# A change to a kernel

A Trainium2 kernel in raw Bass. Each change is traced through the code before it is run; then its result is given, and at the end why.

## The inputs

From the reference program:

~~~python
D_MODEL = 1024
BATCH = 1
SEQ = 256
DEPTH = 2
N_META = 16
EPS = 1e-6
SSD_D_INNER = 2 * D_MODEL
SSD_HEAD_DIM = 64
SSD_HEADS = SSD_D_INNER // SSD_HEAD_DIM
SSD_GROUPS = 8
SSD_HPG = SSD_HEADS // SSD_GROUPS
SSD_STATE = 128
SSD_CONV = 4
SSD_CHUNK = 128
SSD_CONV_DIM = SSD_D_INNER + 2 * SSD_GROUPS * SSD_STATE
SSD_IN_DIM = SSD_D_INNER + SSD_CONV_DIM + SSD_HEADS
MLA_HEADS = 16
MLA_NOPE = 64
MLA_ROPE = 32
MLA_V = 64
MLA_QK = MLA_NOPE + MLA_ROPE
MLA_Q_RANK = 384
MLA_KV_RANK = 256
MLA_IN_DIM = MLA_Q_RANK + MLA_KV_RANK + MLA_ROPE
ROPE_THETA = 10000.0
ATTN_BLOCK = 128
D_FF = 4 * D_MODEL
N_SSD_LAYERS = (DEPTH + 1) // 2
N_MLA_LAYERS = DEPTH // 2
N_MEM = 256
RMS_EPS = 1e-6
N_SUBNORMS = 6
ML_HEADS = 4
ML_QK_DIM = D_MODEL // 2 // ML_HEADS
ML_V_DIM = D_MODEL // ML_HEADS
ML_CHUNK = 64
ML_GATE_CAP = 15.0
ML_IN_WIDTH = 2 * ML_HEADS * ML_QK_DIM + 2 * D_MODEL + 2 * ML_HEADS
SB_HEADS = 16
SB_HEAD_DIM = D_MODEL // SB_HEADS
SB_BLOCK = 128
XA_HEADS = 4
def setup_inputs(seed=0):
    out = dict(first_inputs(seed))
    for name, value in second_inputs(seed + 1).items():
        if name != "x":
            out[name + "_2"] = value
    return out
def setup_inputs(seed=0):
    import zlib
    import numpy as np
    out = dict(_drawn_inputs(seed))
    spreads = {}
    factors = {'ssd_norm': 2.672,
     'mla_q_a_norm': 8.0,
     'mla_kv_a_norm': 8.0,
     'mla_q_norm': 8.0,
     'mla_k_norm': 8.0,
     'mem_norm_gain_2': 28.159,
     'ml_head_gain_2': 51.136,
     'norm_gains_2': 4.818}
    for name, (base, spread) in spreads.items():
        noise = np.random.default_rng([zlib.crc32(name.encode()), seed]).standard_normal(out[name].shape)
        drawn = base * np.exp(spread * noise) if base else spread * noise
        out[name] = __import__('jax').numpy.asarray(drawn.astype(out[name].dtype))
    for name, factor in factors.items():
        out[name] = (out[name] * factor).astype(out[name].dtype)
    return out
~~~

## The kernel

This version passes the check below. Parts that the changes do not touch are left out, as marked.

~~~python
from contextlib import ExitStack
import concourse.bass as bass
from concourse import mybir
ALU = mybir.AluOpType
ACT = mybir.ActivationFunctionType
AX = mybir.AxisListType
F32 = mybir.dt.float32
F32R = mybir.dt.float32r
T1 = 272
T2 = 256
NMETA = 16
TILES = [(0, 16), (16, 128), (144, 128)]
# ... lines 13 to 18 left out
for _n, _w in [("eps", 1), ("one", 1), ("lnmix", 16), ("ones", 128), ("ident", 128), ("tri", 128), ("convw", 128),
# ... lines 20 to 29 left out
KC = {
    "dt": 8, "ssd": 8, "ssdo": 8, "up0": 8, "down0": 8, "up1": 8, "down1": 8,
    "mlain": 8, "wqb": 3, "wk": 2, "wv": 8, "mlao": 8,
    "gate": 8, "mlin": 8, "mlo": 8, "sbqkv": 8, "sbo": 8,
    "xq0": 8, "xkv0": 8, "xo0": 8, "xq1": 8, "xkv1": 8, "xo1": 8, "gu0": 8, "gu1": 8,
# ... lines 35 to 40 left out
def make_plan():
# ... lines 42 to 61 left out
    p += [("gate", 0, 0)] + [("mlin", 0, m) for m in range(24)]
    p += xkv[0][0:6] + out("mlo", xkv[0][6:14])
    p += [("xq0", 0, m) for m in range(8)] + xkv[0][14:16] + out("xo0", xkv[1][0:5])
    p += ffn(0) + xkv[1][5:10]
    p += [("sbqkv", 0, m) for m in range(24)] + xkv[1][10:14] + out("sbo", xkv[1][14:16])
    p += [("xq1", 0, m) for m in range(8)] + out("xo1", [])
    p += ffn(1)
    return p
PLAN = make_plan()
AT = {b: i for i, b in enumerate(PLAN)}
MEMBANK = {("xkv0", 8): 3, ("xkv0", 9): 4, ("xkv0", 10): 5, ("xkv0", 11): 6, ("xkv0", 12): 3, ("xkv0", 13): 4,
         ("xkv1", 8): 3, ("xkv1", 9): 4, ("xkv1", 14): 3, ("xkv1", 15): 4}
NORMS = {"mix0": ("lnmix", 0, 0, T1), "mlp0": ("lnmlp", 0, 0, T1), "mla": ("lnmix", 1, 0, T1),
# ... lines 75 to 81 stand in the diff
    def __call__(self, *event):
        self.n += 1
        if isinstance(event[0], tuple) and len(event) == 1:
            event = event[0]
        assert self.count.setdefault(event, self.n) == self.n, event
        return self.sem, 1
    def __getitem__(self, event):
        event = event if isinstance(event, tuple) else (event,)
        return self.sem, self.count.get(event, 0)
class Nothing:
    def then_inc(self, sem, n):
        return self
class Queue:
    def __init__(self, eng):
        self.eng, self.seen, self.i, self.fed, self.tab, self.root = eng, {}, 0, 0, "", None
    def wait_ge(self, sem, n):
        if self.eng is None:
            return
        assert n >= 1, sem.name
        if self.seen.get(sem.name, 0) < n:
# ... lines 102 to 112 left out
    def activation(self, o, i, f, scale=1.0, bias=0.0, accum=None):
        if self.eng is None:
            return Nothing()
        if accum is None:
# ... lines 117 to 125 left out
    def ts(self, o, a, s1, op0, s2=None, op1=None):
        if self.eng is None:
            return Nothing()
        if op1 is None:
            return self.eng.tensor_scalar(o, a, s1, None, op0)
        return self.eng.tensor_scalar(o, a, s1, s2, op0, op1)
    def stt(self, o, a, s, b, op0, op1):
        if self.eng is None:
            return Nothing()
        return self.eng.scalar_tensor_tensor(out=o, in0=a, scalar=s, in1=b, op0=op0, op1=op1)
# ... lines 136 to 151 left out
def build_program(nc, cpack, xin, memin, W, out):
    with ExitStack() as ctx:
# ... lines 154 to 162 left out
        def cc(name, i=0, w=None, p0=0, p1=128):
            a, full = COLS[name]
            return cp[p0:p1, a + i:a + i + (full - i if w is None else w)]
# ... lines 166 to 179 left out
        banks = [ctx.enter_context(nc.psum_tensor(f"pb{i}", [128, 512], F32)) for i in range(8)]
        SUMS = banks[7]
        RST, RPO, RR2, RKV, RG0, RG1 = range(6)
        def row(n, T):
            return Rbuf[:, n, 0:T]
# ... lines 185 to 203 left out
        use = sig("block_done")
# ... lines 205 to 207 left out
        lnr, rough, nw, rms = sig("ln_of_sum"), sig("rms_rough"), sig("newton_step"), sig("rms_done")
        ah, al = sig("as_high"), sig("as_low")
        xpd, xpp = sig("x_added_dve"), sig("x_added_pool")
# ... lines 211 to 232 left out
        def bank_of(i):
# ... lines 234 to 236 left out
            return banks[3 if name == "mlao" and m == 3 else MEMBANK.get((name, m), i % 3)]
# ... lines 238 to 241 left out
        def pe_bank_free(q, i):
# ... lines 243 to 259 left out
            elif i > AT["mlin", 0, 23]:
                q.wait_ge(*evicted(max(j for j in range(i - 12, i) if bank_of(j) is bank_of(i))))
# ... lines 262 to 268 left out
        def pe_chunks(q, i, T, xs, k0, k1):
            o = bank_of(i)[:, 0:T]
            kc = KC[PLAN[i][0]]
            for k in range(k0, k1):
                xh, xl, ready = xs[k]
                wh = WH[:, i % NWS, k * 128:(k + 1) * 128]
                wl = WL[:, i % NWS, k * 128:(k + 1) * 128]
                q.wait_ge(*ready)
# ... lines 277 to 289 left out
        def hn_chunks(key):
            T = NORMS[key][3]
# ... lines 292 to 294 left out
        def pe_product(q, key, k, T, free):
            paired = key in PAIRED
            last = 4 if paired else 7
            if paired and k < 3:
                slot, ready = 2 * k, pair[key, k]
            else:
                slot = k + 3 if paired else k
                ready = square[key, slot]
            if k == 0 and free:
                q.wait_ge(*free)
            q.wait_ge(*ready)
            t = q.matmul(SUMS[:, 0:T], cc("ones"), SQ[:, slot, 0:T], k == 0, k == last)
            if k == last:
# ... lines 308 to 320 stand in the diff
                q.wait_ge(*square[key, c])
                q.tt(SQ[:, c - 1, 0:T], SQ[:, c - 1, 0:T], SQ[:, c, 0:T], ALU.add).then_inc(*pair(key, c // 2))
        def act_square(q, key, c, a, T, ready):
            q.wait_ge(*ready)
            q.activation(SQ[:, c, 0:T], a, ACT.Square).then_inc(*square(key, c))
        def act_table(q, key, r, T, D, free=None, eps=None):
            q.table(LOGS)
            q.wait_ge(*summed[key])
            if free:
                q.wait_ge(*free)
            q.activation(r, SUMS[0:r.shape[0], 0:T], ACT.Ln, 1.0 / D,
# ... lines 332 to 338 stand in the diff
                q.wait_ge(*rms[q.root])
            q.root = key
            q.stt(w, ss, eps * D, r, ALU.add, ALU.mult).then_inc(*nw(key, 0))
# ... lines 342 to 348 stand in the diff
            q.wait_ge(*ready)
            if free:
                q.wait_ge(*free)
            q.activation(HNH[:, c, 0:T] if d is None else d, x, ACT.Copy, cc(gname, gi * 8 + c, 1)).then_inc(*high(key, c))
            act_square(q, key, c, x, T, ready)
        def dve_norm(q, key, c, h=None, d=None):
            gname, gi, t0, T = NORMS[key]
            if h is None:
                h, d = HNH[:, c, 0:T], HNL[:, c, 0:T]
            q.wait_ge(*high[key, c])
            q.stt(d, X[:, c, t0:t0 + T], cc(gname, gi * 8 + c, 1), h.bitcast(F32), ALU.mult, ALU.subtract).then_inc(*hn(key, c))
        def act_part(q, tag, c, dst, src, free, *ready, scale=1.0):
            for w in ready:
# ... lines 362 to 433 left out
        def pe_prepare(q, g, i):
# ... lines 435 to 438 left out
            if p is None:
# ... lines 440 to 450 left out
            if p is not None:
# ... lines 452 to 457 left out
        def pe_apply(q, g, i):
# ... lines 459 to 462 left out
            if p is not None:
# ... lines 464 to 483 left out
        def pe_group_sums(q, key, s, T, free):
            q.wait_ge(*free)
            for c in range(2):
                q.wait_ge(*square[key, c])
                t = q.matmul(SUMS[:, 0:T], cc("ones"), SQ[:, 2 * s + c, 0:T], c == 0, c == 1)
            t.then_inc(*summed(key))
        def pe_ssd_core(q, g, k):
# ... lines 491 to 501 left out
            elif k == 11:
                pe_group_sums(q, ("ssd", g), g % 2, T1, rms["ssd", g - 1] if g else rms["mix0"])
        def pe_ssd(q):
# ... lines 505 to 534 left out
            for m in range(8):
# ... lines 536 to 539 left out
                pe_feed(q, "mlp0", m, T1, rms["ssd", 7])
# ... lines 541 to 573 left out
        def act_prepare(q, g, i):
# ... lines 575 to 590 left out
            if p is not None:
# ... lines 592 to 597 left out
        def act_ssd_core(q, g, k):
# ... lines 599 to 616 left out
            elif k == 11:
                act_table(q, key, row(RG0 + s, T1), T1, 256, vrow[g - 2, 1] if g > 1 else None)
# ... lines 619 to 636 left out
        def act_ssd(q):
# ... lines 638 to 642 left out
            act_table(q, "mix0", row(RST, T1), T1, 1024)
# ... lines 644 to 673 left out
            for m in range(8):
                i, b = act_block(q, "ssdo", 1, m, T1)
                act_norm(q, "mlp0", m, evd[i], use[AT["ssd", 0, 47]])
        def dve_dt(q, b):
            d = [dtT[0:32, k, :] for k in range(6)]
            q.wait_ge(*use[0])
            q.wait_ge(*rms["mix0"])
            q.tt(d[0], b[0:32, :], row(RST, T1)[0:32, :], ALU.mult).then_inc(*evd(0))
            q.wait_ge(*dta["1+e"])
            q.stt(d[4], d[3], -1.0, d[1], ALU.add, ALU.subtract).then_inc(*dtd("error"))
            q.wait_ge(*dta["ln"])
            q.tt(d[5], d[5], d[2], ALU.add).then_inc(*dtd("softplus"))
# ... lines 686 to 694 left out
        def dve_dt_core(q, k):
            b = banks[3]
            if k == 0:
                q.wait_ge(*dtd["adt"])
                for i, (o, L) in enumerate(TILES):
                    q.scan(dtT[0:32, 3, o:o + L], cc("ones", 0, L, 0, 32), dtT[0:32, 5, o:o + L], 0.0, ALU.mult,
                           ALU.add).then_inc(*acd("scanned", i))
# ... lines 702 to 710 left out
        def dve_prepare(q, g, i):
# ... lines 712 to 715 left out
            if p is not None:
# ... lines 717 to 719 left out
            if p is not None:
# ... lines 721 to 738 left out
        def dve_take(q, g, i):
            o, L, z = ssd_tile(g, i)
            G, y = G6[:, g % 3], YB[:, g % 2]
            if i == 1:
# ... lines 743 to 750 left out
                q.tt(STA[:, 1, :], STA[:, 1, :], banks[6][:, 0:256], ALU.add).then_inc(*sta1(g))
# ... lines 752 to 755 left out
            for c in range(2):
                t = q.stt(y[:, c, o:o + L], G[:, c, o:o + L], cc("ssdd", 2 * g + c, 1),
                          banks[5][:, 128 * c:128 * c + L], ALU.mult, ALU.add)
            t.then_inc(*ytake(g, i))
        def dve_ssd_core(q, g, k):
# ... lines 761 to 776 left out
            elif k == 8:
# ... lines 778 to 780 left out
                q.stt(y[:, :, :], y[:, :, :], 0.5, G6[:, g % 3, 4:6, :], ALU.mult, ALU.mult).then_inc(*gated(g))
            elif k == 12:
                dve_newton(q, key, row(RG0 + s, T1), SUMS[:, 0:T1], 256, rough[key])
            elif k == 13:
                q.wait_ge(*rms[key])
                if g:
                    q.wait_ge(*al["ssd", 2 * g - 1])
                for c in range(2):
                    q.tt(TMP[:, 6 + c, 0:T1], y[:, c, :], row(RG0 + s, T1), ALU.mult).then_inc(*vrow(g, c))
                for c in range(2):
                    q.wait_ge(*ah["ssd", 2 * g + c])
                    q.stt(ASL[:, 2 * g + c, 0:T1], TMP[:, 6 + c, 0:T1], cc("ssdn", 2 * g + c, 1),
                          ASH[:, 2 * g + c, 0:T1].bitcast(F32), ALU.mult, ALU.subtract).then_inc(*al("ssd", 2 * g + c))
        def dve_silu(q, n):
# ... lines 795 to 798 left out
            q.stt(G6[:, n // 6 % 3, n % 6, :], TMP[:, 3 + n % 2, 0:T1], 1.0, v, ALU.add, ALU.mult).then_inc(*silu(n))
        def dve_taps(q, n):
            if n % 6 < 4:
                q.wait_ge(*ident[n])
                for k in range(3):
# ... lines 804 to 806 left out
                    q.stt(v, ssd_source(n)[:, 0:T1 - 3 + k], cc("convw", 32 * k + ssd_channel(n), 1), v, ALU.mult,
                          ALU.add).then_inc(*tap(n, k))
        def dve_normed(q, c):
            q.wait_ge(*rms["mix0"])
            q.wait_ge(*summed["mix0"])
            q.tt(SQ[:, c, 0:T1], X[:, c, 0:T1], row(RST, T1), ALU.mult).then_inc(*xn(c))
        def dve_normed_low(q, c):
            q.wait_ge(*nh[c])
            q.stt(HNL[:, c, 0:T1], SQ[:, c, 0:T1], cc("lnmix", c, 1), HNH[:, c, 0:T1].bitcast(F32), ALU.mult,
                  ALU.subtract).then_inc(*nl(c))
        def dve_x(q, name, r, m, ready):
            i, b = dve_block(q, name, r, m, T1)
            q.wait_ge(*use[i])
            if ready:
                q.wait_ge(*ready)
            q.tt(X[:, m, 0:T1], X[:, m, 0:T1], b, ALU.add).then_inc(*evd(i))
        def dve_ssd(q):
# ... lines 824 to 826 left out
            dve_newton(q, "mix0", row(RST, T1), SUMS[:, 0:T1], 1024, rough["mix0"])
# ... lines 828 to 830 left out
            for n in range(48):
                i, b = dve_block(q, "ssd", 0, n, T1)
                if n < FIRST:
# ... lines 834 to 836 left out
                    q.tt(U[:, n % 2, :], b, row(RST, T1), ALU.mult).then_inc(*evd(i))
# ... lines 838 to 861 left out
            for m in range(8):
                dve_x(q, "ssdo", 1, m, evd[AT["ssdo", 0, m]])
                if m:
                    dve_norm(q, "mlp0", m - 1)
        def pool_ssd(q):
# ... lines 867 to 877 left out
            for m in range(8):
                pool_pair(q, "mlp0", m, T1)
# ... lines 880 to 889 left out
        def pe_mlp(q, l, nxt):
            key = f"mlp{l}"
            xs = hn_chunks(key)
            for kind, q4 in mlp_order():
                for m in range(8):
# ... lines 895 to 898 left out
                    else:
                        pe_block(q, f"down{l}", q4, m, MT[l], as_chunks(("up", l, q4), q4 % 2 * 8, 8, MT[l]))
                        if q4 == 3:
                            pe_feed(q, nxt, m, NORMS[nxt][3], rms[key])
        def act_mlp(q, l, nxt):
            key, T = f"mlp{l}", MT[l]
            for kind, q4 in mlp_order():
                if kind == "down" and q4 == 3:
                    q.table(LOGS)
                for m in range(8):
                    if kind == "up":
                        n, c = 8 * q4 + m, q4 % 2 * 8 + m
                        i, b = act_block(q, f"up{l}", 0, n, T)
                        if n == 0:
                            act_table(q, key, row(RST, T), T, 1024,
# ... lines 914 to 924 left out
        def dve_mlp(q, l, nxt):
            key, T = f"mlp{l}", MT[l]
            for kind, q4 in mlp_order():
                for m in range(8):
                    if kind == "up":
# ... lines 930 to 933 left out
                        if n == 0:
                            r = row(RST, T)
                            dve_newton(q, key, r, SUMS[:, 0:T], 1024, rough[key])
                            q.wait_ge(*rms[key])
                            if l:
                                q.wait_ge(*evd[AT["down0", 3, 7]])
                            q.tt(row(RR2, T), r, r, ALU.mult).then_inc(*r2(l))
                        dve_part(q, ("up", l, q4), m, ASL[:, c, 0:T], TMP[:, n % 4, 0:T], ASH[:, c, 0:T])
                    else:
# ... lines 943 to 948 left out
                        q.tt(TMP[:, 6 + n % 2, 0:T], b, row(RR2, T), ALU.mult).then_inc(*evd(i))
                        if q4 == 3 and m:
                            dve_norm(q, nxt, m - 1)
        def pool_mlp(q, l, nxt):
            T, t0 = MT[l], T1 - MT[l]
            for kind, q4 in mlp_order():
                for m in range(8):
# ... lines 956 to 960 left out
                    else:
# ... lines 962 to 967 left out
                        q.tt(X[:, m, t0:T1], X[:, m, t0:T1], TMP[:, 6 + n % 2, 0:T], ALU.add).then_inc(*xadd(l, q4, m))
                        if q4 == 3:
                            pool_pair(q, nxt, m, NORMS[nxt][3])
# ... lines 971 to 1013 left out
        def pe_kv_roots(q):
            q.wait_ge(*rms["mla"])
            for c in range(2):
                q.wait_ge(*square["kv", c])
                t = q.matmul(SUMS[:, 0:T1], cc("ones"), SQ[:, 3 + c, 0:T1], c == 0, c == 1)
# ... lines 1019 to 1026 left out
        def pe_q_roots(q):
            q.wait_ge(*rms["col", "kv"])
# ... lines 1029 to 1033 left out
        def pe_ksum(q, c):
# ... lines 1035 to 1037 left out
            t = q.matmul(SUMS[0:16, 0:T1], cc("sel2", 14 - 2 * c, 16), SQ[:, c % 3, 0:T1], c == 0, c == 7)
# ... lines 1039 to 1127 left out
        def pe_transposed(q, p):
# ... lines 1129 to 1132 left out
            else:
                q.wait_ge(*rkd["ss"])
# ... lines 1135 to 1169 left out
        def pe_mla(q):
            xs = hn_chunks("mla")
            for n, j in enumerate(LATENT):
                pe_block(q, "mlain", 0, j, T1, xs)
                if n == 0:
                    pe_rest(q, "mla", T1)
# ... lines 1176 to 1228 left out
            for m in range(4, 8):
                pe_block(q, "mlao", 0, m, T2, ox)
                pe_feed(q, "mlp1", m, T2, al["o", 7])
# ... lines 1232 to 1242 left out
        def act_columns(q, key, c0, n):
            q.wait_ge(*rcs[key])
            q.activation(RC[:, c0:c0 + n], banks[5][:, c0:c0 + n], ACT.Ln, 1.0, cc("eps")).then_inc(*lnr("col", key))
            q.wait_ge(*lnr["col", key])
            q.activation(RC[:, c0:c0 + n], RC[:, c0:c0 + n], ACT.Exp, -0.5).then_inc(*rough("col", key))
# ... lines 1248 to 1276 left out
        def act_root(q, p):
            r = RH[:, p % 2, :]
            q.wait_ge(*qss[p])
            q.activation(r[:, 4:8], r[:, 0:4], ACT.Ln, 1.0 / 96, cc("eps")).then_inc(*lnq(p))
# ... lines 1281 to 1284 left out
        def act_mla(q):
# ... lines 1286 to 1289 left out
            for n, j in enumerate(LATENT):
                act_block(q, "mlain", 0, j, T1)
                if n == 0:
                    act_table(q, "mla", row(RST, T1), T1, 1024, r2[0])
# ... lines 1294 to 1298 left out
                if n == 3:
                    act_table(q, "kv", row(RKV, T1), T1, 256)
# ... lines 1301 to 1313 left out
            q.wait_ge(*rkd["ss"])
            q.activation(RK[0:16, 0, :], RK[0:16, 1, :], ACT.Ln, 1.0 / 96, cc("eps", 0, 1, 0, 16)).then_inc(*lnr("rk"))
            q.wait_ge(*lnr["rk"])
            q.activation(RK[0:16, 0, :], RK[0:16, 0, :], ACT.Exp, -0.5).then_inc(*rough("rk"))
# ... lines 1318 to 1348 left out
            for m in range(8):
                i, b = act_block(q, "mlao", 0, m, T2)
                act_norm(q, "mlp1", m, evd[i], use[AT["mlain", 0, 2]])
        def dve_low_lat(q, j):
            q.wait_ge(*ah["lat", j])
            q.stt(ASL[:, j, 0:T1], ql[:, j, :], cc("qan", j, 1) if j < 3 else cc("kvan", j - 3, 1),
                  ASH[:, j, 0:T1].bitcast(F32), ALU.mult, ALU.subtract).then_inc(*al("lat", j))
            if j > 2:
                q.wait_ge(*ah["meta", j - 3])
                q.stt(LML[:, j - 3, :].rearrange("p (a b) -> p a b", b=16),
# ... lines 1359 to 1361 left out
        def dve_rope_keys(q, k):
            v = TMP[64:96, 0, 0:T1]
            w = TMP[64:128, 1, 0:T1]
            if k == 0:
                q.wait_ge(*rms["kv"])
                q.stt(w, SUMS[64:128, 0:T1], 256 * 1e-6, row(RKV, T1)[64:128, :], ALU.add, ALU.mult).then_inc(*kpe("inverse"))
# ... lines 1368 to 1373 left out
            elif k == 2:
                q.wait_ge(*kpe["cos"])
                q.wait_ge(*rcs["kv"])
                q.tt(kpr[64:96, 1, :], kpr[64:96, 0, :], v, ALU.add).then_inc(*kpe("turned"))
                q.wait_ge(*kpe["turned"])
                q.copy(kpr[96:128, 1, :], kpr[64:96, 1, :]).then_inc(*kpe("twice"))
            elif k == 3:
                q.wait_ge(*kpe["twice"])
                q.wait_ge(*kpe["inverse"])
                q.stt(kpr[64:128, 1, :], kpr[64:128, 1, :], 1.0 / 256, w, ALU.mult, ALU.mult).then_inc(*kpe("scaled"))
        def dve_columns(q, key, c0, n):
            dve_newton(q, ("col", key), RC[:, c0:c0 + n], banks[5][:, c0:c0 + n], 1, rough["col", key])
        def dve_value(q, v):
# ... lines 1387 to 1389 left out
            q.wait_ge(*rms["col", "kv"])
            if n == 0:
                q.stt(vmt[0:32, 4 * f:4 * f + 4, :], b[0:32, :].rearrange("p (a b) -> p a b", b=128), RC[0:32, 2:3],
# ... lines 1393 to 1395 left out
        def dve_query(q, p):
# ... lines 1397 to 1399 left out
            q.stt(Qt[:, p % 2, :].rearrange("p (e t) -> p e t", e=2),
                  banks[p % 2][:, :].rearrange("p (e t) -> p e t", e=2), cc("qn"), bc(cc("cs", NMETA, T2), 2),
                  ALU.mult, ALU.mult).then_inc(*qd(p))
        def dve_weigh_key(q, h):
            q.wait_ge(*kfill[h // 2])
            q.wait_ge(*bk[h])
            q.stt(Kt[:, h, :], Kt[:, h, :], cc("kn1"), banks[2][:, 0:T1], ALU.mult, ALU.mult).then_inc(*kw(h))
# ... lines 1407 to 1415 left out
        def dve_root_end(q, p):
            r = RH[:, p % 2, :]
            dve_newton(q, ("q", p), r[:, 4:8], r[:, 0:4], 96, rq[p])
            q.wait_ge(*rms["q", p])
            q.stt(r[:, 8:12].rearrange("p (e n) -> p e n", n=2), r[:, 4:8].rearrange("p (e n) -> p e n", n=2), SC,
# ... lines 1421 to 1439 left out
        def dve_mla(q):
            dve_norm(q, "mla", 7)
            R = row(RST, T1)
            for n, j in enumerate(LATENT):
                i, b = dve_block(q, "mlain", 0, j, T1)
                if n == 0:
                    dve_newton(q, "mla", R, SUMS[:, 0:T1], 1024, rough["mla"])
                    q.wait_ge(*rms["mla"])
                if n == 4:
                    dve_newton(q, "kv", row(RKV, T1), SUMS[:, 0:T1], 256, rough["kv"])
# ... lines 1450 to 1461 left out
            kv16 = row(RKV, T1)[0:16, :]
            for c in range(8):
# ... lines 1464 to 1466 left out
                if c == 5:
                    dve_columns(q, "q", 0, 2)
                    q.wait_ge(*rms["col", "q"])
# ... lines 1470 to 1476 left out
            q.tt(RK[0:16, 1, :], RK[0:16, 1, :], SUMS[0:16, 0:T1], ALU.mult).then_inc(*rkd("sums"))
            q.wait_ge(*rkd["sums"])
            q.tt(RK[0:16, 1, :], RK[0:16, 1, :], banks[5][0:16, 16:16 + T1], ALU.add).then_inc(*rkd("ss"))
            dve_block(q, "wv", 0, 0, 512)
            dve_query(q, 0)
            dve_newton(q, "rk", RK[0:16, 0, :], RK[0:16, 1, :], 96, rough["rk"])
            q.wait_ge(*rms["rk"])
# ... lines 1484 to 1519 left out
            for m in range(8):
# ... lines 1521 to 1523 left out
                q.tt(X[:, m, NMETA:T1], X[:, m, NMETA:T1], b, ALU.add).then_inc(*evd(i))
                if m == 0:
                    dve_split(q, i + 2)
                else:
                    dve_norm(q, "mlp1", m - 1)
        def pool_mla(q):
# ... lines 1530 to 1543 left out
            for m in range(8):
                pool_pair(q, "mlp1", m, T2)
# ... lines 1546 to 1551 left out
        yadd, ylast = sig("y_added"), sig("y_complete")
        ynorm = sig("y_normed_post")
        memsc = sig("mem_rooted")
        POSTS = ["mlo", "xo0", "fd0", "sbo", "xo1", "fd1"]
        NEXT = {"mlo": "xa0", "xo0": "ffn0", "fd0": "sb", "sbo": "xa1", "xo1": "ffn1", "fd1": None}
        GAIN = {"mlo": 1, "xo0": 3, "fd0": 5, "sbo": 7, "xo1": 9, "fd1": 11}
        HNFREE = {"xa0": ("mlin", 0, 23), "ffn0": ("xq0", 0, 7), "sb": ("gu0", 0, 43), "xa1": ("sbqkv", 0, 23),
                  "ffn1": ("xq1", 0, 7)}
        LAST = {"ml": ("down1", 3, 7), "xa0": ("mlin", 0, 23), "ffn0": ("xq0", 0, 7), "sb": ("fd0_5", 1, 7),
                "xa1": ("sbqkv", 0, 23), "ffn1": ("xq1", 0, 7)}
        FILL = {"mlo": [("k", 0, 6), ("k", 0, 7), ("v", 0, 0), ("v", 0, 1), ("v", 0, 2)],
                "xo0": [("k", 1, m) for m in range(5)],
                "fd0": [("k", 1, 5), ("k", 1, 6), ("k", 1, 7), ("v", 1, 0)],
# ... lines 1565 to 1572 stand in the diff
        def y_ready(post, m):
            if post[0:2] != "fd":
                return evd[AT[post, 0, m]]
            l = int(post[2])
            return yadd[l, 3, m] if m < 7 else ylast[l]
        def mem_tag(l):
            return f"mem{l}"
        def mem_parts(l, kind, m):
            if l == 0:
                return as_chunks("mem0", 8, 8, T2)
            if kind == "k" and m < 5:
                return as_chunks("mem0", 8, 8, T2)
            if kind == "k" or m == 0:
# ... lines 1586 to 1589 left out
        def pe_v_rows(q, ids, xs, j):
# ... lines 1591 to 1594 left out
            for t in range(2):
                o = bank_of(ids[t])[:, 0:256]
                for k in range(4):
                    xh, xl, ready = xs[4 * j + k]
                    wh = WH[:, ids[j] % NWS, 256 * k:256 * k + 256]
                    wl = WL[:, ids[j] % NWS, 256 * k:256 * k + 256]
                    q.wait_ge(*ready)
# ... lines 1602 to 1645 left out
        def pe_post(q, post, ax, free, begun=()):
# ... lines 1647 to 1654 left out
        def pe_post_norm(q, post):
            fill, nxt = FILL[post], NEXT[post]
# ... lines 1657 to 1661 left out
            if post == "xo1":
# ... lines 1663 to 1666 left out
            for m in range(8 if nxt else 0):
                pe_feed(q, nxt, m, T2, rms[post])
# ... lines 1669 to 1671 left out
        def pe_wave(q, post):
            nxt = NEXT[post]
# ... lines 1674 to 1678 left out
            for c in range(8):
                pe_product(q, nxt, c, T2, rms[post])
# ... lines 1681 to 1687 left out
        def act_post_norm(q, post):
            fill, nxt = FILL[post][FIRSTS[post]:], NEXT[post]
# ... lines 1690 to 1692 left out
            act_table(q, post, row(RPO, T2), T2, 1024, ynorm[POSTS[n - 1], 7] if n else None)
            for f in fill[:1]:
                act_fill_begin(q, *f)
            if post == "xo1":
                act_split(q, AT["xo1", 0, 7] + 1)
# ... lines 1698 to 1702 left out
                    for f in fill[m // 2 + 1:m // 2 + 2]:
                        act_fill_begin(q, *f)
        def dve_post(q, post):
            n = POSTS.index(post)
            for m in range(8):
                i, b = dve_block(q, post, 0, m, T2)
                if post == "xo1" and m == 7:
                    dve_split(q, i + 1)
                q.wait_ge(*use[i])
                if n:
                    q.wait_ge(*x_added(POSTS[n - 1], m))
                q.copy(Y[:, m, :], b).then_inc(*evd(i))
        def dve_post_norm(q, post):
# ... lines 1716 to 1725 stand in the diff
                    q.tt(d, d, Y[:, m, :], ALU.add).then_inc(*xpd(post, m))
                if nxt and m:
                    dve_norm(q, nxt, m - 1)
            q.wait_ge(*rms[post])
            for m in range(8):
                if m and m % 2 == 0:
                    for f in fill[m // 2:m // 2 + 1]:
                        dve_fill(q, *f)
                q.wait_ge(*y_ready(post, m))
                q.stt(Y[:, m, :], Y[:, m, :], cc("ng", gi * 8 + m, 1), r, ALU.mult, ALU.mult).then_inc(*ynorm(post, m))
                if m:
                    add(m - 1)
            add(7)
        def pool_post(q, post):
# ... lines 1740 to 1750 stand in the diff
        MEMPARTS = {"mem0": (8, lambda: use[AT["down1", 3, 7]]), "mem1": (8, lambda: use[AT["fd0_5", 1, 7]]),
                    "mem2": (0, lambda: use[AT["fd0_5", 0, 7]])}
        def act_mem(q, tag, c):
            c0, free = MEMPARTS[tag]
            act_part(q, tag, c, ASH[:, c0 + c, 0:T2], MR[:, c, :], free(), memsc[c])
        def dve_mem(q, tag, c):
            c0 = MEMPARTS[tag][0]
            dve_part(q, tag, c, ASL[:, c0 + c, 0:T2], MR[:, c, :], ASH[:, c0 + c, 0:T2])
        at[0] = base
        gt = carve(6, T2)
        KQ = carve(2, 2, T2)
        vtk2 = carve(2, 2, 256)
# ... lines 1763 to 1776 left out
        def pe_gate_core(q, k):
            if k == 1:
                q.wait_ge(*rms["ml"])
                for t in range(2):
                    mm = q.transpose(banks[4][:, 128 * t:128 * t + 128], row(RST, T2)[:, 128 * t:128 * t + 128], cc("ident"))
                mm.then_inc(*rtp("ml"))
# ... lines 1783 to 1786 left out
        def pe_ml_core(q, h, k):
            s = h % 2
            E = E3[:, s, :]
            if k == 0:
# ... lines 1791 to 1801 left out
                if not h:
                    q.wait_ge(*rtc["ml"])
# ... lines 1804 to 1821 left out
            elif k == 3:
                key = "ml", h
                q.wait_ge(*(rms["ml", h - 1] if h else rms["mem"]))
                for c in range(2):
                    q.wait_ge(*square[key, c])
                    q.matmul(SUMS[:, 0:T2], cc("ones"), SQ[:, 2 * s + c, 0:T2], c == 0, False)
                q.wait_ge(*dsq[h])
                q.matmul(SUMS[:, 0:T2], cc("ones"), SQ[:, 4 + s, 0:T2], False, True).then_inc(*summed(key))
        def pe_mlstm(q):
            xs = hn_chunks("ml")
            pe_block(q, "gate", 0, 0, T2, xs)
            pe_rest(q, "ml", T2)
            for n in range(24):
# ... lines 1835 to 1845 left out
                if n < 8:
                    pe_feed(q, "mem", n, T2, rms["ml"])
                if n == 8:
                    pe_rest(q, "mem", T2)
# ... lines 1850 to 1853 left out
            pe_post(q, "mlo", as_chunks("ml", 0, 8, T2, 2), rms["ml", 3])
            pe_post_norm(q, "mlo")
# ... lines 1856 to 1867 left out
        def act_ml_core(q, h, k):
# ... lines 1869 to 1876 left out
            elif k == 2:
# ... lines 1878 to 1882 left out
                for c in range(2):
                    q.activation(SQ[:, 2 * s + c, 0:T2], banks[5][:, 256 * c:256 * c + 256],
                                 ACT.Square).then_inc(*square(("ml", h), c))
            elif k == 3:
                act_table(q, ("ml", h), row(RG0 + s, T2), T2, 256, hg[h - 2] if h > 1 else None, 0.0)
            elif k == 5:
                act_part(q, "ml", h, ASH[:, 2 * h:2 * h + 2, 0:T2], HH[:, s], use[AT["down1", 2, 7]], hgo[h])
        def act_mlstm(q):
            act_block(q, "gate", 0, 0, T2)
            act_table(q, "ml", row(RST, T2), T2, 1024, r2[1])
            for n in range(24):
# ... lines 1894 to 1901 left out
                if j == 3:
# ... lines 1903 to 1905 left out
                    if h == 0:
                        q.wait_ge(*rtc["ml"])
# ... lines 1908 to 1912 left out
                if n == 8:
                    act_table(q, "mem", RM[:, :], T2, 1024)
                for x, k in ml_cores(n):
                    act_ml_core(q, x, k)
                if n < 8:
                    act_square(q, "mem", n, MR[:, n, :], T2, (s_mem, 16))
# ... lines 1919 to 1924 left out
            act_post(q, "mlo")
            act_post_norm(q, "mlo")
        def dve_gate_core(q, k):
            g = [gt[0:4, i, :] for i in range(6)]
            one = cc("onerow", 0, 256, 0, 4)
            if k == 0:
                q.wait_ge(*evd[AT["gate", 0, 0]])
                q.ts(gt[0:64, 0, :], gt[0:64, 0, :], cc("gatb", 0, 1, 0, 64), ALU.add).then_inc(*gd("biased"))
            elif k == 1:
                q.wait_ge(*rtp["ml"])
                q.copy(RT[:, :], banks[4][:, 0:256].rearrange("p (t c) -> p t c", t=2)[:, :, 0]).then_inc(*rtc("ml"))
# ... lines 1936 to 1939 left out
            elif k == 2:
                q.wait_ge(*ga["ln"])
                q.stt(g[1], g[1], 0.0, g[2], ALU.min, ALU.subtract).then_inc(*gd("log_f"))
                q.wait_ge(*gd["log_f"])
                q.scan(g[3], one, g[1], 0.0, ALU.mult, ALU.add).then_inc(*gd("b"))
# ... lines 1945 to 1949 left out
                q.tt(g[5], g[3], g[4], ALU.add).then_inc(*gd("bm"))
# ... lines 1951 to 1953 left out
        def dve_ml_core(q, h, k):
# ... lines 1955 to 1958 left out
            if k == 0:
# ... lines 1960 to 1968 left out
                q.stt(E, banks[4][:, 0:384], 128 ** -0.5, E, ALU.mult, ALU.mult).then_inc(*dm(h))
            elif k == 2:
# ... lines 1971 to 1974 left out
                q.stt(SQ[:, 4 + s, 0:T2], dn, 2e-6, dn, ALU.mult, ALU.mult).then_inc(*dsq(h))
            elif k == 4:
                r = row(RG0 + s, T2)
                dve_newton(q, ("ml", h), r, SUMS[:, 0:T2], 256, rough["ml", h], 0.0)
                q.wait_ge(*rms["ml", h])
                if h > 1:
                    q.wait_ge(*al["ml", h - 2])
                for c in range(2):
                    t = q.stt(H[:, c, :], banks[5][:, 256 * c:256 * c + 256], cc("hg", 2 * h + c, 1), r, ALU.mult, ALU.mult)
                t.then_inc(*hg(h))
            elif k == 5:
                q.wait_ge(*hgo[h])
                dve_part(q, "ml", h, ASL[:, 2 * h:2 * h + 2, 0:T2], H, ASH[:, 2 * h:2 * h + 2, 0:T2])
        def dve_mlstm(q):
            R = row(RST, T2)
            dve_norm(q, "ml", 7)
            i, b = dve_block(q, "gate", 0, 0, T2)
            dve_newton(q, "ml", R, SUMS[:, 0:T2], 1024, rough["ml"])
            q.wait_ge(*rms["ml"])
            q.wait_ge(*use[i])
            q.tt(gt[0:64, 0, :], b[0:64, :], R[0:64, :], ALU.mult).then_inc(*evd(i))
            for n in range(24):
# ... lines 1997 to 2005 left out
                elif j > 3:
                    if h:
                        q.wait_ge(*mtanh[h - 1, j])
                    q.stt(TMP[:, j % 2, 0:T2], b, 0.5, R, ALU.mult, ALU.mult).then_inc(*evd(i))
# ... lines 2010 to 2012 left out
                    q.ts(SO[:, s, j - 4, :], TMP[:, 2 + j % 2, 0:T2], 0.5, ALU.mult, 0.5, ALU.add).then_inc(*so(h, j))
                if n < 5:
                    dve_gate_core(q, n)
                if n == 8:
                    dve_newton(q, "mem", RM[:, :], SUMS[:, 0:T2], 1024, rough["mem"])
# ... lines 2018 to 2027 left out
            dve_post(q, "mlo")
            dve_post_norm(q, "mlo")
        def pool_mlstm(q):
# ... lines 2031 to 2041 left out
            for n in range(24):
                core(n)
                if n < 8:
                    pool_pair(q, "mem", n, T2)
            for m in range(6):
                core(24 + m)
            pool_post(q, "mlo")
            pool_post_norm(q, "mlo")
# ... lines 2050 to 2092 left out
        def pe_cross(q, l):
# ... lines 2094 to 2120 left out
            pe_post(q, f"xo{l}", ax, rms[key], begun)
            pe_post_norm(q, f"xo{l}")
        def act_xa_core(q, l, h, k):
# ... lines 2124 to 2137 left out
            else:
                act_part(q, f"xa{l}", h, ASH[:, 2 * h:2 * h + 2, 0:T2],
                         banks[6][:, :].rearrange("p (c q) -> p c q", c=2),
                         use[AT["mlo", 0, 7] if l == 0 else AT["sbo", 0, 7]], xov[l, h])
        def act_cross(q, l):
            key = f"xa{l}"
            q.table(LOGS)
            for m in range(8):
                act_block(q, f"xq{l}", 0, m, T2)
                if m == 0:
                    act_table(q, key, row(RST, T2), T2, 1024, evd[AT[LAST[key]]])
# ... lines 2149 to 2174 left out
        def dve_cross(q, l):
            key = f"xa{l}"
            R = row(RST, T2)
            dve_norm(q, key, 7)
            for m in range(8):
                i, b = dve_block(q, f"xq{l}", 0, m, T2)
                if m == 0:
                    if l:
                        dve_split(q, i + 1)
                    dve_newton(q, key, R, SUMS[:, 0:T2], 1024, rough[key])
                    q.wait_ge(*rms[key])
# ... lines 2186 to 2218 left out
        def pe_ffn(q, l):
            key, post = f"ffn{l}", f"fd{l}"
            xs = hn_chunks(key)
            for kind, q4 in ffn_order():
# ... lines 2223 to 2231 left out
                else:
                    for m in range(8):
                        pe_block(q, fd_name(l, q4), q4 % 2, m, T2, as_chunks(("gu", l, q4), q4 % 2 * 8, n, T2))
                        if q4 == 3:
                            pe_feed(q, post, m, T2, rms[key])
            pe_post_norm(q, post)
        def act_ffn(q, l):
            key, post = f"ffn{l}", f"fd{l}"
            for kind, q4 in ffn_order():
                c0, n = QUART[q4]
                if kind == "up":
                    for j in range(n):
                        x = c0 + j
                        i, b = act_block(q, f"gu{l}", 0, 2 * x, T2)
                        if x == 0:
                            act_table(q, key, row(RST, T2), T2, 1024, evd[AT[LAST[key]]])
# ... lines 2248 to 2267 left out
        def dve_ffn(q, l):
            key, post = f"ffn{l}", f"fd{l}"
            R = row(RST, T2)
            dve_norm(q, key, 7)
            if l:
                dve_split(q, AT["xo1", 0, 7] + 2)
            for kind, q4 in ffn_order():
                c0, n = QUART[q4]
                if kind == "up":
                    for j in range(n):
# ... lines 2278 to 2280 left out
                        if x == 0:
                            dve_newton(q, key, R, SUMS[:, 0:T2], 1024, rough[key])
                            q.wait_ge(*rms[key])
# ... lines 2284 to 2286 left out
                        q.stt(v, b, 0.5, R, ALU.mult, ALU.mult).then_inc(*evd(i))
# ... lines 2288 to 2290 left out
                        q.stt(v, TMP[:, 3 + x % 2, 0:T2], 1.0, v, ALU.add, ALU.mult).then_inc(*gsil(l, x))
# ... lines 2292 to 2297 left out
                else:
                    for m in range(8):
# ... lines 2300 to 2309 left out
                        if q4 == 3 and m == 7:
                            q.wait_ge(*evd[i])
                            q.wait_ge(*yadd[l, 2, 7])
                            q.tt(Y[:, 7, :], Y[:, 7, :], TMP[:, 6 + x % 2, 0:T2], ALU.add).then_inc(*ylast(l))
# ... lines 2314 to 2316 left out
        def pool_ffn(q, l):
            post = f"fd{l}"
            for q4 in (1, 2, 3):
                for m in range(8 if q4 < 3 else 7):
# ... lines 2321 to 2324 left out
                    q.tt(Y[:, m, :], Y[:, m, :], TMP[:, 6 + x % 2, 0:T2], ALU.add).then_inc(*yadd(l, q4, m))
                    if q4 == 3:
                        pool_pair(q, post, m, T2)
# ... lines 2328 to 2337 left out
        wex, sbo = sig("w_exp"), sig("sb_out_ps")
        def sb_cores(n):
            return [(c, n - 3 * c - 3) for c in range(8) if n - 3 * c - 3 in (0, 2, 3)]
        def pe_sb_core(q, c, k):
# ... lines 2342 to 2365 left out
            else:
# ... lines 2367 to 2369 left out
                for e in range(2):
# ... lines 2371 to 2374 left out
                    q.matmul(o[:, 128:256], vtk3[:, s, 1, 64 * e:64 * e + 64], w[:, 256:384], False, True,
                             True).then_inc(*sbo(c, e))
        def pe_sb(q):
# ... lines 2378 to 2389 left out
            pe_post(q, "sbo", as_chunks("sb", 0, 8, T2), rms["sb"])
            pe_post_norm(q, "sbo")
        def act_sb_core(q, c, k):
# ... lines 2393 to 2409 left out
            else:
                act_part(q, "sb", c, ASH[:, c, 0:T2], banks[6][:, 0:T2], use[AT["fd0_5", 0, 7]], sbo[c, 1])
# ... lines 2412 to 2428 left out
        def dve_sb_core(q, c, k):
            s = c % 2
            if k == 0:
                q.wait_ge(*vtt[c])
                if c > 1:
                    q.wait_ge(*sbo[c - 2, 1])
                q.copy(vtk3[:, s, :, :], banks[5][:, 0:256].rearrange("p (i d) -> p i d", i=2)).then_inc(*vtd(c))
                for e in range(2):
                    L = Ls[:, s, e, :]
                    q.wait_ge(*ll[c, e])
                    q.stt(L, banks[3 + e][:, 0:384], 0.0, L, ALU.max, ALU.add).then_inc(*lsp(c, e))
            elif k == 2:
                for e in range(2):
                    q.wait_ge(*zs[c, e])
                    if c > 1:
                        q.wait_ge(*sbo[c - 2, e])
                    q.tt(Ws[:, s, e, :], banks[3 + e][:, 0:384], cc("n384"), ALU.add).then_inc(*zd(c, e))
            else:
                dve_part(q, "sb", c, ASL[:, c, 0:T2], banks[6][:, 0:T2], ASH[:, c, 0:T2])
        def dve_sb(q):
            R = row(RST, T2)
            dve_norm(q, "sb", 7)
            for n in range(24):
# ... lines 2452 to 2454 left out
                if n == 0:
                    dve_newton(q, "sb", R, SUMS[:, 0:T2], 1024, rough["sb"])
                    q.wait_ge(*rms["sb"])
# ... lines 2458 to 2460 left out
                if j == 0:
                    q.stt(QK[:, s, 0, :], b, 0.125, R, ALU.mult, ALU.mult).then_inc(*evd(i))
# ... lines 2463 to 2487 left out
        def sync_program(q):
# ... lines 2489 to 2498 left out
            for c in range(8):
                q.wait_ge(*x_added("fd1", c))
# ... lines 2501 to 2570 left out
def kernel(**inputs):
# ... lines 2572 to 2606 left out
    ml = f["ml_w_in_2"][0]
# ... lines 2608 to 2703 left out
    mem = feat(f["mem_2"][0])
# ... lines 2705 to 2715 left out
~~~

## The check

Each version is built for the chip and then run in the instruction-level simulator with its race detector on. The run must end, and the outputs must be finite and agree with the reference within bounds. A version can fail by a data race, a semaphore race, a deadlock, NaN or inf, wrong values, a read of memory that it has not written, or a refusal by the build. The simulator fills memory that was never written with NaN and refuses most reads of bytes that still belong to an earlier tile.

## Change 1, to the kernel above

~~~diff
--- before.py
+++ after.py
@@ -75,7 +75,8 @@
          "mlp1": ("lnmlp", 1, NMETA, T2), "ml": ("ng", 0, NMETA, T2), "xa0": ("ng", 2, NMETA, T2),
          "ffn0": ("ng", 4, NMETA, T2), "sb": ("ng", 6, NMETA, T2), "xa1": ("ng", 8, NMETA, T2),
          "ffn1": ("ng", 10, NMETA, T2)}
-PAIRED = ("mlp0", "mla", "mlp1", "ml", "mem", "mlo", "xo0", "fd0", "sbo", "xo1", "fd1")
+PAIRED = ("mlp0", "mla", "mlp1", "ml", "mem", "mlo", "xo0", "fd0", "sbo", "xo1", "fd1", "xa0", "ffn0")
+AHEAD = ("xa0", "ffn0")
 class Sig:
     def __init__(self, sem):
         self.sem, self.n, self.count = sem, 0, {}
@@ -308,13 +309,13 @@
                 t.then_inc(*summed(key))
         def pe_feed(q, key, c, T, free):
             if key in PAIRED:
-                k = {4: 0, 6: 1, 7: 2}.get(c, -1)
+                ks = {7: [0, 1]}.get(c, []) if key in AHEAD else {6: [0], 7: [1, 2]}.get(c, [])
             else:
-                k = c - 3
-            if k >= 0:
+                ks = [c - 3] if c >= 3 else []
+            for k in ks:
                 pe_product(q, key, k, T, free)
         def pe_rest(q, key, T):
-            for k in range(3 if key in PAIRED else 5, 5 if key in PAIRED else 8):
+            for k in range(2 if key in AHEAD else 3 if key in PAIRED else 5, 5 if key in PAIRED else 8):
                 pe_product(q, key, k, T, None)
         def pool_pair(q, key, c, T):
             if c % 2 and c < 6:
@@ -332,7 +333,7 @@
                          cc("eps", 0, 1, 0, r.shape[0]) if eps is None else eps).then_inc(*lnr(key))
             q.wait_ge(*lnr[key])
             q.activation(r, r, ACT.Exp, -0.5).then_inc(*rough(key))
-        def dve_newton(q, key, r, ss, D, ready, eps=1e-6):
+        def dve_newton(q, key, r, ss, D, ready, eps=1e-6, to=None):
             w = TMP[0:r.shape[0], 5, 0:r.shape[1]]
             q.wait_ge(*ready)
             if q.root:
@@ -342,7 +343,7 @@
             q.wait_ge(*nw[key, 0])
             q.stt(w, w, -0.5 / D, r, ALU.mult, ALU.mult).then_inc(*nw(key, 1))
             q.wait_ge(*nw[key, 1])
-            q.stt(r, w, 1.5, r, ALU.add, ALU.mult).then_inc(*rms(key))
+            q.stt(r if to is None else to, w, 1.5, r, ALU.add, ALU.mult).then_inc(*rms(key))
         def act_norm(q, key, c, ready, free, d=None):
             gname, gi, t0, T = NORMS[key]
             x = X[:, c, t0:t0 + T]
@@ -1565,8 +1566,10 @@
                 "sbo": [("v", 1, 3)], "xo1": [], "fd1": []}
         WAVE = {"sbo": "xq1", "xo1": "gu1"}
         FIRSTS = {"mlo": 1, "xo0": 1, "fd0": 1, "sbo": 0, "xo1": 0, "fd1": 0}
+        def pool_adds(post):
+            return (1, 3, 5, 6) if post == "fd1" else (1, 3, 5, 7)
         def x_added(post, m):
-            return (xpp if m % 2 else xpd)[post, m]
+            return (xpp if m in pool_adds(post) else xpd)[post, m]
         def x_before(post, m):
             n = POSTS.index(post)
             return x_added(POSTS[n - 1], m) if n else xadd[1, 3, m]
@@ -1716,10 +1719,10 @@
             fill, nxt, gi = FILL[post][FIRSTS[post]:], NEXT[post], GAIN[post]
             for f in FILL[post][:FIRSTS[post]] + fill[:1]:
                 dve_fill(q, *f)
-            r = row(RPO, T2)
-            dve_newton(q, post, r, SUMS[:, 0:T2], 1024, rough[post])
+            r = banks[5][:, 0:T2] if post in ("xo1", "fd1") else row(RPO, T2)
+            dve_newton(q, post, row(RPO, T2), SUMS[:, 0:T2], 1024, rough[post], to=r)
             def add(m):
-                if m % 2 == 0:
+                if m not in pool_adds(post):
                     d = X[:, m, NMETA:T1]
                     q.wait_ge(*ynorm[post, m])
                     q.wait_ge(*x_before(post, m))
@@ -1740,11 +1743,13 @@
             for m in range(8):
                 pool_pair(q, post, m, T2)
         def pool_post_norm(q, post):
-            for m in (1, 3, 5, 7):
+            for m in pool_adds(post):
                 d = X[:, m, NMETA:T1]
                 q.wait_ge(*ynorm[post, m])
                 q.wait_ge(*x_before(post, m))
                 q.tt(d, d, Y[:, m, :], ALU.add).then_inc(*xpp(post, m))
+                if NEXT[post] in AHEAD and m > 1:
+                    pool_pair(q, NEXT[post], m - 2, T2)
         def dve_mem_root(q, c):
             q.wait_ge(*rms["mem"])
             q.stt(MR[:, c, :], MR[:, c, :], cc("memn", c, 1), RM[:, :], ALU.mult, ALU.mult).then_inc(*memsc(c))
~~~

### Trace

1. Hunks in order.
- `PAIRED` gains xa0 and ffn0, and `AHEAD` names the same two.
- `pe_feed` and `pe_rest` get new schedules for the products into `SUMS` (bank 7).
- `dve_newton` gets `to`, used only by its last write.
- `pool_adds` swaps two residual adds of fd1: m=6 goes to Pool, m=7 to DVE. `x_added` follows it.
- In `dve_post_norm`, the root of xo1 and fd1 goes to `banks[5][:, 0:256]`, and `add` tests `pool_adds`.
- `pool_post_norm` adds `pool_pair` calls for xa0 and ffn0, writing `SQ` slots 0, 2, 4 and incrementing `pair`.

2. Are all five products issued exactly once, with one start and one stop?
- A paired `pe_product` has k=0,1,2 on slots 0,2,4, then k=3 on slot 6 and k=4 on slot 7; `last = 4`.
- xa0: c=7 gives [0,1]; `pe_rest` is `range(2, 5)`. Total 0..4.
- mlp0, mem and the other old paired keys: c=6 gives [0], c=7 gives [1,2], rest is `range(3, 5)`. Total 0..4.
- sb, unpaired: c=3..7 gives 0..4, rest is `range(5, 8)`. Total 0..7.
- `pe_mla` feeds mlp1 only for m=4..7, which still contains 6 and 7. The counts hold.

3. Does each pair have a producer for the new keys?
- mlo has NEXT xa0. Pool runs add 1; add 3, `pool_pair(1)`; add 5, `pool_pair(3)`; add 7, `pool_pair(5)`.
- All of 1, 3, 5 are odd and below 6, so `pair(key, c // 2)` yields indices 0, 1, 2. xo0 to ffn0 is identical.
- xa1 and ffn1 are not in `PAIRED`, so `pe_wave`'s `for c in range(8)` keeps the eight-product form.

4. Is the in-place add ordered against its neighbours?
- It reads slots c-1 and c after `q.wait_ge(*square[key, c])`. `square` increments for this key come from ACT in order c=0..7, and ScalarE is a strict FIFO, so the count for c includes c-1.
- PE reads slot 0 only after `pair[key, 0]`.
- Slots 1, 3, 5 are no longer read by PE. Pool's read ends before `pair` rises, and PE's last product waits on the pairs, so `summed` covers it.
- A later writer of `SQ` comes after `act_table`'s `q.wait_ge(*summed[key])` on ACT.
- On the other side, the xa0 squares follow ACT's table for mlo, which waited for `summed["mlo"]`.
- Pool touches the same partitions in all these adds and pairs, so the warning about Q7 cores reading each other's partitions does not bite.

5. Can the new Pool waits close a cycle?
- Pool add 5 now sits behind square 1, which needs Pool add 1 and ACT's norm 1. ACT reaches norm 1 without anything from add 5.
- Pool add 7 sits behind square 3, needing Pool add 3, already issued.
- DVE's `dve_norm(nxt, m - 1)` waits for `high`, which needs only adds with an index up to m-1. At m=6 it wants high 5, so Pool add 5, so square 1. That is earlier work.
- PE at c=7 waits for pair 1: square 3 plus Pool add 5, hence ynorm 5. The old c=7 waited for square 4, which needs DVE `add(4)`, issued after ynorm 5. The same fills on DVE lie in front of both, so no later fill is demanded than before.
- `pe_rest` wants pair 2, behind add 7 and ynorm 7; the old rest wanted square 7, later still. No cycle follows.

6. Does delaying product 0 of old keys from c=4 to c=6 lose a wait?
- The `free` wait moves together with the k=0 matmul that it protects, so bank 7 is not overwritten early. Later products lie behind it on PE.
- In the final stretch of `pe_mlp` and `pe_mlstm` the Pool pairs are issued at c=1,3,5, before c=7 needs them.

7. fd1's moved adds.
- Pool, m=6: waits for `ynorm["fd1", 6]`, then `x_before` = `x_added("xo1", 6)`. For xo1 the tuple is (1,3,5,7), so that is `xpd`, the engine that wrote it.
- DVE: `add(6)` skips; `add(7)` waits for ynorm 7 and `xpp` of xo1, 7, then increments `xpd("fd1", 7)`.
- The old readers of `X[:, 6]` for ffn1 are ACT's copy into `HNH` and square and DVE's norm; all feed the ffn1 results that fd1's ynorm depends on.
- sync waits for `x_added("fd1", c)`, which resolves to `xpp` for 6 and `xpd` for 7. Each semaphore has a single incrementing engine, and no later post looks up fd1. The names resolve.

8. Bank 5 as the root's home: operand rules.
- Final newton write: in0 TMP (SBUF), in1 RPO row (SBUF), out PSUM in fp32. The Trainium skill's PSUM page allows VectorE 4-byte writes.
- The Y scaling reads Y from SBUF and `r` from PSUM: one PSUM tensor input, within the limit of one; the gain is a pointer scalar in SBUF.
- Width 256 fp32 is 1024 bytes of a 2048-byte bank.
- Read after write on the same engine: `q.wait_ge(*rms[post])` stands in front of the Y loop, and `rms` is raised by the write to `to`.
- `w` takes its shape from the RPO row, so no shape changes.

9. Bank 5 against other users.
- Before xo1, cross-attention work may use bank 5. Its results feed `ax`, which every xo1 block consumes, and DVE's newton waits for ACT's `rough`, hence for `summed` and the xo1 squares. All earlier bank 5 work precedes it.
- During xo1's norm: xo1 has no `FILL`. The wave runs gu1 blocks; `bank_of` prints `MEMBANK.get((name, m), i % 3)`, and gu1 is not in `MEMBANK`, so banks 0..2. Lines 234 to 236 and 1674 to 1678 are left out and might name others; no printed line places gu1 in bank 5.
- ffn1 and fd1 blocks also fall to `i % 3`. fd1's newton is the next writer, on DVE after xo1's reads.
- sbo keeps the SBUF row, so its memory fill and following attention cores are not affected.

10. RPO row reuse. ACT's table for fd1 waits for `ynorm["xo1", 7]`, later than newton's last read of RPO. Between them DVE only reads bank 5. TMP slot 5 is still guarded by `rms[q.root]`.

11. Weighing. No printed fault on any schedule. The riskiest new access is the PSUM root in bank 5 read across the xo1 wave; `MEMBANK.get((name, m), i % 3)` keeps gu1 out of it as far as printed. The Pool pairing is closed by `q.wait_ge(*square[key, c])` and PE's pair wait. The forecast is a pass, with the hidden wave lines as the main doubt.

Verdict before the run: it passes the check (chance of passing: 82 in 100).

### Result

The version passed the check.

## Why change 1 passed

A near version failed with a data race:

~~~text
PsumBankConflict: PSUM bank conflict (core 0): PE WRITE(pb7) and the earlier DVE READ(pb7) both use PSUM bank 7, partitions 0-31, and nothing orders them: the earlier instruction is DVE instruction #1183 and engine PE is only synchronized with DVE instructions through #1180.
[cut]
~~~

From that version to this one:

~~~diff
--- before.py
+++ after.py
@@ -1720,5 +1720,5 @@
             for f in FILL[post][:FIRSTS[post]] + fill[:1]:
                 dve_fill(q, *f)
-            r = SUMS[:, 256:256 + T2]
+            r = banks[5][:, 0:T2] if post in ("xo1", "fd1") else row(RPO, T2)
             dve_newton(q, post, row(RPO, T2), SUMS[:, 0:T2], 1024, rough[post], to=r)
             def add(m):
~~~

The delicate place is where the root of xo1 and fd1 lives. DVE's Newton step writes it and increments `rms(key)`. The eight Y scalings then read `r`, all after that increment. PE's next products take it as their `free` wait: `pe_feed(q, nxt, m, T2, rms[post])`, and in the wave `pe_product(q, nxt, c, T2, rms[post])`. The first product also waits for its own `square` or `pair`, which covers the Y scalings of the early chunks but not the later ones. So neither wait orders the first of those matmuls after all eight Y reads.

The near version set `r = SUMS[:, 256:256 + T2]` for all six posts, which is bank 7, where PE writes `SUMS[:, 0:T]`. The columns are disjoint but the bank is the same. The message reports PE WRITE(pb7) against DVE READ #1183, with PE synchronised only through #1180. The message names no source line, but the two versions differ only in `r`, and the only bank 7 reads that this adds are the Y scalings.

This version uses `banks[5][:, 0:T2] if post in ("xo1", "fd1") else row(RPO, T2)`. The printed return of `bank_of` gives gu1 `i % 3`, so banks 0 to 2, and the other four posts read the root from SBUF. The rule that decides, same bank and quadrant whatever the columns, comes from the message and the Trainium skill's PSUM page.

On a chip. No chip run of this version is shown, and a pass in the simulator leaves that open.

The trace in hindsight. The forecast was right. Steps 8 and 9 decided it: a legal PSUM operand, and a bank that no wave matmul writes in the printed lines. The trace did not say why the root may not share bank 7, namely that `rms[post]` and the first `square` or `pair` release PE before the Y reads end; the near version's run shows the missing order. Step 9 rested partly on left-out lines of `bank_of` and `pe_wave`. The pass settles its doubt for the checker: no conflict on bank 5 was reported. It also settles that the Pool pairs of steps 3 to 5 give no deadlock or race in the simulator.

To carry over. When a value read many times moves from SBUF into a PSUM bank, check that the other engine's next write to that bank waits for the last read, not merely for the semaphore that announces the value; disjoint columns do not help.
